# A change to a kernel

A Trainium2 kernel in raw Bass. Each change is traced through the code before it is run; then its result is given, and at the end why.

## The inputs

From the reference program:

~~~python
D_MODEL = 1024
BATCH = 1
SEQ = 256
DEPTH = 1
A_HEADS = 8
A_HEAD_DIM = 64
A_WIDTH = A_HEADS * A_HEAD_DIM
MOBA_BLOCK = 256
MOBA_TOPK = 3
MOBA_Q_CHUNK = 32
B_HEADS = 8
B_NOPE = 64
B_ROPE = 32
B_V = 64
B_WIDTH = B_HEADS * B_V
Q_LORA = 256
KV_LORA = 128
MLA_Q_BLOCK = 128
PEER_HEADS = 8
PEER_NKEYS = 128
PEER_EXPERTS = PEER_NKEYS * PEER_NKEYS
PEER_HALF = 128
PEER_QDIM = 2 * PEER_HALF
PEER_TOPK = 16
PEER_TOKEN_CHUNK = 128
ROPE_THETA = 10000.0
RMS_EPS = 1e-6
IN_WIDTHS = (A_WIDTH, A_WIDTH, A_WIDTH, Q_LORA, KV_LORA, B_ROPE, D_MODEL, D_MODEL)
IN_TOTAL = 3 * A_WIDTH + Q_LORA + KV_LORA + B_ROPE + 2 * D_MODEL
DEPTH_2 = 2
PLE_DIM = 256
N_EVEN = (DEPTH_2 + 1) // 2
N_ODD = DEPTH_2 // 2
A_WIDTH_2 = D_MODEL // 2
A_GROUPS = 4
A_GROUP_DIM = A_WIDTH_2 // A_GROUPS
A_CHUNK = 128
B_HEADS_2 = 4
B_HEAD_DIM = (D_MODEL // 2) // B_HEADS_2
B_WIDTH_2 = B_HEADS_2 * B_HEAD_DIM
B_CONV = 4
B_CHUNK = 64
C_HEADS = 8
C_HEAD_DIM = D_MODEL // (2 * C_HEADS)
Q_BLOCK = 128
def setup_inputs(seed=0):
    out = dict(first_inputs(seed))
    for name, value in second_inputs(seed + 1).items():
        if name != "x":
            out[name + "_2"] = value
    return out
def setup_inputs(seed=0):
    import zlib
    import numpy as np
    out = dict(_drawn_inputs(seed))
    spreads = {}
    factors = {'mix_norm_g': 7.725,
     'q_norm_g': 8.0,
     'kv_norm_g': 8.0,
     'ffn_norm_g': 26.08,
     'gmlp_v_gain_2': 3.643,
     'gdn_a_log_2': 3.092,
     'attn_q_gain_2': 2.991,
     'attn_k_gain_2': 3.301,
     'diff_lambda_2': 5.582,
     'ln_ple_2': 5.002}
    for name, (base, spread) in spreads.items():
        noise = np.random.default_rng([zlib.crc32(name.encode()), seed]).standard_normal(out[name].shape)
        drawn = base * np.exp(spread * noise) if base else spread * noise
        out[name] = __import__('jax').numpy.asarray(drawn.astype(out[name].dtype))
    for name, factor in factors.items():
        out[name] = (out[name] * factor).astype(out[name].dtype)
    return out
~~~

## The kernel

This version passes the check below. Parts that the changes do not touch are left out, as marked.

~~~python
from contextlib import ExitStack
import math
import numpy as np
import concourse.bass as bass
from concourse import mybir
F32 = mybir.dt.float32
F32R = mybir.dt.float32r
BF16 = mybir.dt.bfloat16
U32 = mybir.dt.uint32
I32 = mybir.dt.int32
ACT = mybir.ActivationFunctionType
ALU = mybir.AluOpType
AX_X = mybir.AxisListType.X
P = 128
SEQ, D = 256, 1024
NT = SEQ // P
KD = D // P
# ... lines 18 to 20 left out
A_H, A_DH = 8, 64
B_H, B_NOPE, B_ROPE, B_V = 8, 64, 32, 64
B_DK = B_NOPE + B_ROPE
# ... lines 24 to 38 left out
T_START, T_QUERY, T_EXPERTS, T_EVEN, T_MLP, T_PLE, T_ODD = 0, 1, 2, 3, (4, 7), (5, 8), 6
R_START, R_QUERY, R_LAST, R_EVEN, R_MLP, R_PLE, R_ODD = 0, 1, 2, 3, (4, 7), (5, 8), 6
# ... lines 41 to 51 left out
R_LAM = R_SG + 128
R_ALOG = R_LAM + 256
R_DT = R_ALOG + 4
R_ALL = R_DT + 4
N_FREQ = A_DH // 2 + B_ROPE // 2
ROWS_OVER = -(-R_ALL // SEQ)
def chunk_plan():
    plan, first = [], {}
    def rows(name, src, blocks, c0, width):
# ... lines 61 to 81 left out
    for layer in range(2):
# ... lines 83 to 95 left out
PLAN, FIRST = chunk_plan()
# ... lines 97 to 100 left out
QUAD = 4
# ... lines 102 to 126 left out
def share(semaphore, signals):
    base, shared = 0, {}
    for name, count in signals:
        shared[name] = (semaphore, base)
        base += count
    return shared
SHARED = {
# ... lines 134 to 140 stand in the diff
                       ("o1_T", 4)]),
    **share("fill_read_dve", [("qb_E", 4), ("y_E", 4), ("m_E", 4), ("pk_E", 2),
# ... lines 143 to 149 stand in the diff
    **share("small_dve", [("angles", 1), ("cn", 1), ("rope_a", 1), ("cT", 3), ("rope_q", 1),
                          ("rope_k", 1), ("rope_b", 2), ("y", 4), ("best", 1), ("picks", 1),
                          ("x_final", 4), ("sp", 2), ("g_ready", 1), ("k_map", 1),
                          ("q_map", 1), ("kb_map", 1), ("kd_factor", 1), ("y0", 1), ("oc", 2), ("lam_dots", 2),
                          ("o1", 2)]),
    **share("small_pool", [("l2_r", 1), ("v_mean", 1), ("vb", 1), ("v_r", 1), ("gv", 1), ("kd", 1),
                           ("dec_q", 1), ("zg", 1), ("o_r", 2),
                           ("o1_r", 4)]),
    **share("small_pe", [("gcT", 2), ("gcrow", 2), ("mix", 2)]),
}
def program(nc, ins, out):
    ctx = ExitStack()
    with ctx:
# ... lines 163 to 166 left out
        def sem(name):
            name = SHARED.get(name, (name, 0))[0]
            if name not in sems:
                sems[name] = ctx.enter_context(nc.semaphore(name))
            return sems[name]
        def upto(name, value):
            return value + SHARED.get(name, (name, 0))[1]
# ... lines 174 to 186 left out
        ident = small("ident", [P, P])
# ... lines 188 to 220 left out
        stat = small("stat", [P, 64])
        sq16 = small("sq16", [P, 16])
        sq32 = small("sq32", [P, 32])
# ... lines 224 to 229 left out
        r12 = sum1[:, 0, :]
        rsq = sum1[:, 1, :]
        def big(name, kb, shape, dtype=F32):
            assert kb * KB + 4 * int(np.prod(shape[1:])) <= 128 * KB, name
            return at(name, BIG + int(kb * KB), shape, dtype)
        X = big("X", 120, [P, NT, D])
# ... lines 236 to 280 left out
        rows = big("rows", 0, [P, R_ALL])
        hq_hi = big("hq_hi", 0, [P, KD, SEQ], F32R)
        hq_lo = big("hq_lo", 8, [P, KD, SEQ], F32R)
        RD = big("RD", 93, [P, NT, P])
# ... lines 285 to 332 left out
        O1 = big("O1", 73, [P, NT, D])
        SQ = big("SQ", 81, [P, NT, D])
        H_hi = big("H_hi", 33, [P, 2, SEQ], F32R)
        H_lo = big("H_lo", 35, [P, 2, SEQ], F32R)
        H_r = big("H_r", 37, [P, 2, SEQ])
        H_q = big("H_q", 39, [P, 2, SEQ])
# ... lines 339 to 345 stand in the diff
        x_spill = nc.dram_tensor("x_spill", [P, NT * D], F32).ap()
        acc = [ctx.enter_context(nc.psum_tensor(f"acc{i}", [P, 512], F32)) for i in range(4)]
        col = [ctx.enter_context(nc.psum_tensor(f"col{i}", [P, 512], F32)) for i in range(2)]
        mb = [ctx.enter_context(nc.psum_tensor(f"mb{i}", [P, 512], F32)) for i in range(2)]
        norm_banks = [col[0], col[1], mb[0], mb[1]]
        def banks_of(turn):
            return acc if turn == T_EXPERTS else norm_banks
        def gain_of(turn, k):
            n = 8 * GAINS.index(TURNS[turn]) + k
            return cols[:, n:n + 1]
        def have_rstd(eng, which, t=NT - 1):
            eng.wait_ge(sem("rstd"), NT * which + t + 1)
        iota_ps = acc[0][:, 0:P]
        first_ps = acc[0][:, P:P + SEQ]
# ... lines 360 to 365 stand in the diff
            if kind == "col":
                return ins[name][b]
# ... lines 368 to 383 left out
        def acc_full(eng, g, bank):
            if bank < 3:
                eng.wait_ge(sem("acc_full"), 3 * GROUPS.index(g) + bank + 1)
            else:
                used(eng, last_of[g])
# ... lines 389 to 391 left out
        def _(sp):
            sp.dma_start(X[:, 0, :], x_dram[:, 0, :]).then_inc(sem("x0_in"), 16)
            sp.dma_start(cols[:, :], ins["cols"]).then_inc(sem("cols_in"), 16)
            def load(j, src=None, i=0):
                s = j % RING
                use = j // RING + i
                if j >= RING:
                    sp.wait_ge(sem(f"hi{s}"), upto(f"hi{s}", use))
                    sp.wait_ge(sem(f"lo{s}"), upto(f"lo{s}", use))
                width = PLAN[j][4]
                sp.dma_start(w_raw[:, s, 0:width], src_of(j) if src is None else src).then_inc(
                    sem(f"raw{s}"), 16)
            j = 0
            while j < len(PLAN):
                if j == RING:
                    sp.dma_start(pos_i[:, :], ins["positions"]).then_inc(sem("pos_in"), 16)
                    sp.dma_start(rows_f[:, :], ins["freqs"].to_broadcast([P, N_FREQ])).then_inc(
                        sem("freq_in"), 16)
                if j == FIRST["query"] + 8:
                    sp.wait_ge(sem("ev_wout"), upto("ev_wout", 4))
                    sp.dma_start(x_spill, X[:, :, :]).then_inc(sem("x_spilled"), 16)
                    sp.dma_start(KST[:, :, :], ins["sub_keys"]).then_inc(sem("keys_in"), 16)
                if j == FIRST["zba"]:
                    used(sp, V0 + 1)
                    sp.wait_ge(sem("x_spilled"), 16)
                    sp.dma_start(XB[:, :, :], x_spill).then_inc(sem("x_back"), 16)
                    sp.wait_ge(sem("gate"), STEPS)
                    sp.dma_start(WST[:, :, :], ins["gmlp_w"]).then_inc(sem("wst_in"), 16)
                    sp.wait_ge(sem("W_lo"), ROWS_OVER)
                    sp.dma_start(rows[:, :], ins["rows"].to_broadcast([P, R_ALL])).then_inc(
                        sem("rows_in"), 16)
# ... lines 423 to 433 left out
            for b in range(4):
                t, c = b // 2, slice((b % 2) * 512, (b % 2 + 1) * 512)
                sp.wait_ge(sem("x_ple1"), upto("x_ple1", b + 1))
                sp.dma_start(out_dram[:, t, c], X[:, t, c]).then_inc(sem("stored"), 16)
            sp.wait_ge(sem("stored"), 64)
            sp.wait_ge(sem("x_spilled"), 16)
        @block.tensor
        def _(pe):
# ... lines 442 to 445 left out
            def row_chunk(j, i, hi, lo, first, last, freed=None, second_half=None):
                s = j % RING
                chunk_in(j, i)
                for t in range(NT):
                    if t and second_half:
                        second_half()
                    for n, (a, b) in enumerate(splits_of(j)):
# ... lines 453 to 458 left out
                        if last and 2 * t + n < 3:
                            m.then_inc(sem("acc_full"), 1)
                m.then_inc(sem(f"used{s}"), 1)
            def row_group(g, freed, hi=None, lo=None, blocks=None, norm=None, before=None,
                          stream=None):
                j0 = FIRST[g]
                hi = hi or (lambda k: lambda t: hT_hi[:, k, t * P:(t + 1) * P])
                lo = lo or (lambda k: lambda t: hT_lo[:, k, t * P:(t + 1) * P])
                count = last_of[g] - j0 + 1
                for k in range(count):
                    b = k if blocks is None else blocks[k]
                    if norm is not None:
                        block_in(norm, k)
                    if stream and b % 2 == 0:
                        pe.wait_ge(sem(stream + "_E"), upto(stream + "_E", b // 2 + 1))
                    if before and k == before[0]:
                        before[1]()
                    row_chunk(j0 + k, 0, hi(b), lo(b), k == 0, k == count - 1, freed)
# ... lines 477 to 489 left out
            def turn_part(turn, src, t, b):
                for kk in range(2):
                    k = 2 * b + kk
                    m = pe.transpose(banks_of(turn)[b][:, kk * SEQ + t * P:kk * SEQ + (t + 1) * P],
                                     src[:, t, k * P:(k + 1) * P], ident[:, :])
                if t == NT - 1:
                    m.then_inc(sem("xnT"), 1)
            def raw_T(turn, ev):
                for t in range(NT):
                    for b in range(4):
                        if b % 2 == 0:
# ... lines 501 to 507 stand in the diff
                        pe.wait_ge(sem(name + "_E"), upto(name + "_E", b + n0 - 1))
                    for c, src in parts:
                        rows_, n = src.shape[1], src.shape[0]
                        m = pe.transpose(mb[b % 2][0:rows_, c:c + n], src, ident[:, :])
                    m.then_inc(sem(name + "_T"), 1)
            pe.wait_ge(sem("ident"), 2)
# ... lines 514 to 629 left out
            def gates(s):
# ... lines 631 to 636 left out
                m.then_inc(sem("gate"), 1)
# ... lines 638 to 672 left out
            row_group("zba", "ev_v", norm=T_EVEN)
            pe.wait_ge(sem("ones"), 1)
            pe.wait_ge(sem("r_diag"), 1)
            for t in range(NT):
                m = mm(mb[0][:, t * P:(t + 1) * P], ones[:, :], RD[:, t, :], start=True, stop=True)
            m.then_inc(sem("r_row"), 1)
            for n in range(12):
                if n >= 2:
                    pe.wait_ge(sem("conv"), n - 1)
# ... lines 682 to 690 stand in the diff
                if t == 0:
                    pe.wait_ge(sem("g_ready"), upto("g_ready", 1))
                mm(mb[t][:, 0:G_H], masks[:, 2, :], stat[:, 16 + 4 * t:20 + 4 * t], start=True,
                   stop=True).then_inc(sem("gcT"), 1)
            for t in range(NT):
# ... lines 696 to 698 left out
                mm(acc[t][:, :], ones[:, :], DG[:, t, :, :].rearrange("p h f -> p (h f)"),
# ... lines 700 to 815 left out
            def gated_projection(layer):
                turn = T_PLE[layer]
                pe.wait_ge(sem("p_split"), layer + 1)
                row_group(f"ple{layer}", f"ev_mlp{layer}",
                          lambda k: lambda t: p_hi[:, k, t * P:(t + 1) * P],
                          lambda k: lambda t: p_lo[:, k, t * P:(t + 1) * P],
                          before=(1, lambda: raw_T(turn, f"ev_mlp{layer}")))
                row_group(f"gate{layer}", f"ev_ple{layer}", norm=turn)
            raw_T(T_MLP[0], "ev_out_e")
# ... lines 825 to 831 stand in the diff
            fills("qk1", [[(kk * SEQ + t * P, (Q1 if b < 4 else K1)[:, t, (2 * (b % 4) + kk) * P:
                                                                 (2 * (b % 4) + kk + 1) * P])
# ... lines 834 to 869 left out
        def _(act):
            f = nc.scalar.activation
            counts = {}
            def then(ins, name):
                counts[name] = counts.get(name, 0) + 1
                ins.then_inc(sem(name), 1)
                act.wait_ge(sem(name), upto(name, counts[name]))
            def split(j, i=0):
# ... lines 878 to 881 left out
                w = PLAN[j][4] if j < len(PLAN) else D
                f(w_hi[:, s, 0:w], w_raw[:, s, 0:w], ACT.Copy).then_inc(sem(f"hi{s}"), 1)
            done = [0]
            def split_to(j):
# ... lines 886 to 893 stand in the diff
                        f(junk[:, t, c], X[:, t, c], ACT.Square, scale=D ** -0.5,
                          accum_out=ss[:, t, h:h + 1]).then_inc(sem("ss"), 1)
            def turned(turn, dst=hT_hi, first=None):
                for k in range(KD):
                    if k % 2 == 0:
                        act.wait_ge(sem("xnT"), 4 * turn + k // 2 + 1)
                    f(dst[:, k, :], banks_of(turn)[k // 2][:, (k % 2) * SEQ:(k % 2 + 1) * SEQ],
                      ACT.Copy, scale=gain_of(turn, k)).then_inc(sem("hT_hi"), 1)
                    if first and k == 1:
                        first()
            def evacuate(g, dst, func, ev, which):
                have_rstd(act, which)
                for t in range(NT):
                    for n in range(2):
                        acc_full(act, g, 2 * t + n)
                        o = dst(t, n)
                        f(o, acc[2 * t + n][:, 0:o.shape[1]], func,
                          scale=rstd[:, t:t + 1]).then_inc(sem(ev), 1)
            halves = lambda m: lambda t, n: m[:, t, n * 512:(n + 1) * 512]
            def stream_hi(name, fills=range(4)):
                for b in fills:
                    act.wait_ge(sem(name + "_T"), upto(name + "_T", b + 1))
                    f(hT_hi[:, 2 * b:2 * b + 2, :].rearrange("p k s -> p (k s)"), mb[b % 2][:, :],
                      ACT.Copy).then_inc(sem(name + "_H"), 1)
            act.wait_ge(sem("eps"), 1)
            nc.scalar.dma_start(X[:, 1, :], x_dram[:, 1, :]).then_inc(sem("x1_in"), 16)
# ... lines 920 to 930 left out
            f(ang[:, :, :, :], ang[:, :, :, :], ACT.Sin).then_inc(sem("trig"), 1)
# ... lines 932 to 938 left out
            f(stat[:, 4:6], stat[:, 0:2], ACT.Sqrt, bias=epsc[:, 0:1], scale=1.0 / Q_LORA).then_inc(
                sem("crms"), 1)
            f(stat[:, 6:8], stat[:, 2:4], ACT.Sqrt, bias=epsc[:, 0:1], scale=1.0 / KV_LORA).then_inc(
                sem("crms"), 1)
# ... lines 943 to 947 left out
            for b in range(4):
                act.wait_ge(sem("qa_T"), upto("qa_T", b + 1))
                f(QTA[:, 2 * b:2 * b + 2, :].rearrange("p a s -> p (a s)"), mb[b % 2][:, :],
                  ACT.Copy).then_inc(sem("qa_E"), 1)
            for b in range(1, 8, 2):
                act.wait_ge(sem("qb_T"), upto("qb_T", b + 1))
                f(QTB[0:B_DK, 2 * b:2 * b + 2, :].rearrange("p a s -> p (a s)"), mb[1][0:B_DK, :],
                  ACT.Copy).then_inc(sem("qb_A"), 1)
            def copy_probs(u, dst, full, free, n, signal):
# ... lines 957 to 959 left out
                f(dst[:, n % 2, :], mb[n % 2][:, 0:3 * P], ACT.Copy).then_inc(sem(signal), 1)
            for u in range(A_H + B_H):
                scale = (A_DH if u < A_H else B_DK) ** -0.5
# ... lines 963 to 965 left out
                f(Pr[:, u % 2, 0:P], Sm[:, u % 2, 0:P], ACT.Exp, bias=mx[:, u, 0:1], scale=scale,
                  accum_out=sums[:, u, 0:1]).then_inc(sem("exp0"), 1)
                f(Pr[:, u % 2, P:3 * P], Sm[:, u % 2, P:3 * P], ACT.Exp, bias=mx[:, u, 1:2],
                  scale=scale, accum_out=sums[:, u, 1:2]).then_inc(sem("exp"), 1)
# ... lines 970 to 973 left out
            split_to(FIRST["br_b"] + 4)
# ... lines 975 to 982 stand in the diff
                if n == 4:
                    turned(T_EXPERTS)
                split_to(FIRST["query"] + n + 4)
                used(act, FIRST["query"] + n)
                f(QPT[:, n, :], col[n % 2][:, 0:SEQ], ACT.Copy).then_inc(sem("qp"), 1)
            for b in range(8):
                act.wait_ge(sem("scT"), b + 1)
                f(SC[:, b // 4, 4 * (b % 4):4 * (b % 4) + 4, :].rearrange("p a n -> p (a n)"),
                  mb[b % 2][:, :], ACT.Copy, scale=rstd[:, b // 4:b // 4 + 1]).then_inc(sem("sc"), 1)
# ... lines 992 to 1010 left out
            f(tk_bv[:, :, :, :], tk_bv[:, :, :, :], ACT.Exp).then_inc(sem("best_exp"), 1)
# ... lines 1012 to 1017 left out
            def first_hi(q):
                f(W0_hi[:, q, :], act_e[:, q, :], ACT.Copy).then_inc(sem("W_hi"), 1)
# ... lines 1020 to 1023 left out
            def gated_hi(r, q):
# ... lines 1025 to 1028 left out
                f(W_hi[:, q, :], act_e[:, c, :], ACT.Copy).then_inc(sem("W_hi"), 1)
# ... lines 1030 to 1035 left out
            v_round(0)
            with act.Fori(1, NKEYS // 4 - 1) as r:
# ... lines 1038 to 1072 stand in the diff
                for t in range(NT):
                    for h in range(G_H):
# ... lines 1075 to 1078 left out
            split_to(FIRST["uv"] + 8)
            for t in range(NT):
                acc_full(act, "uv", 2 * t)
                f(UV[:, t, 0:512], acc[2 * t][:, :], ACT.Gelu_apprx_tanh,
                  scale=r12[:, t:t + 1]).then_inc(sem("ev_uv"), 1)
                acc_full(act, "uv", 2 * t + 1)
                for g in range(M_G):
                    x = f(UV[:, t, 512 + g * P:512 + (g + 1) * P],
                          acc[2 * t + 1][:, g * P:(g + 1) * P], ACT.Gelu_apprx_tanh,
                          scale=r12[:, t:t + 1], accum_out=gsum[:, 4 * t + g:4 * t + g + 1])
                x.then_inc(sem("ev_uv"), 1)
            act.wait_ge(sem("gc"), 2)
            f(egc[:, :], gc[:, :], ACT.Exp).then_inc(sem("egc"), 1)
# ... lines 1092 to 1098 left out
            for t in range(NT):
                act.wait_ge(sem("gdiff"), 2 * t + 1)
                f(decA[:, t, :, :], decA[:, t, :, :], ACT.Exp, scale=-1.0).then_inc(sem("dec"), 1)
                act.wait_ge(sem("gdiff"), 2 * t + 2)
                f(decAT[:, t, :, :], decAT[:, t, :, :], ACT.Exp).then_inc(sem("dec"), 1)
                act.wait_ge(sem("glast"), t + 1)
                f(gl[:, 8 * t:8 * t + 8], gl[:, 8 * t:8 * t + 8], ACT.Exp).then_inc(sem("gl"), 1)
            act.wait_ge(sem("egc"), upto("egc", 1))
            def times_egc(dst, src, ready, name):
                act.wait_ge(sem(ready), upto(ready, 1))
                for t in range(NT):
                    for h in range(G_H):
                        x = f(dst[:, t, h, :], src[:, t, h, :], ACT.Copy,
                              scale=egc[:, 4 * t + h:4 * t + h + 1])
                x.then_inc(sem(name), 1)
            times_egc(QDt, Qt, "q_map", "qd")
            for n in range(1, 8, 2):
                act.wait_ge(sem("fT_T"), upto("fT_T", n + 1))
                f(fT[:, n % 4, n // 4, :, :].rearrange("p h d -> p (h d)"), mb[1][:, :],
                  ACT.Copy).then_inc(sem("fT_A"), 1)
# ... lines 1119 to 1121 left out
            for s, (result, _, _, _) in enumerate(SOLVE):
# ... lines 1123 to 1126 left out
                for t in range(NT):
                    if result in PLAIN:
                        n = NT * s + t
                        act.wait_ge(sem("sv"), n + 1)
                        f(plain[result][:, t, :, :].rearrange("p h f -> p (h f)"),
                          (acc + col)[n % 6][:, :], ACT.Copy).then_inc(sem("sv_A"), 1)
# ... lines 1133 to 1140 left out
            def mlp(layer):
# ... lines 1142 to 1152 left out
                split_to(j0 + 5)
                relu2(1, j0 + 1, 0, 1)
                split_to(j0 + MLP_SKIP + AHEAD)
# ... lines 1156 to 1159 left out
                        if q % 2 == 0:
                            relu2(2 * r + 2 + q // 2, j + q, r, (q // 2) % 2)
# ... lines 1162 to 1184 stand in the diff
                act.wait_ge(sem("qk_ss"), m + 1)
                f(sq32[:, :], sq32[:, :], ACT.Sqrt, bias=epsc[:, 0:1], scale=1.0 / C_DH).then_inc(
                    sem("qk_root"), 1)
            split_to(FIRST["out_o"] + 4)
# ... lines 1189 to 1197 left out
            for w in range(2 * C_H):
# ... lines 1199 to 1201 left out
                f(PR1[:, w % 4, 0:P], S1[:, w % 2, 0:P], ACT.Exp, bias=mx1[:, w, 0:1],
                  accum_out=sum1[:, w, 0:1]).then_inc(sem("exp1a"), 1)
                f(PR1[:, w % 4, P:3 * P], S1[:, w % 2, P:3 * P], ACT.Exp, bias=mx1[:, w, 1:2],
# ... lines 1205 to 1208 left out
                    squares1(0)
            copy_probs(0, PT1, "aT", "pv1", C_H - 1, "aT_E")
# ... lines 1211 to 1219 stand in the diff
        @block.gpsimd
        def _(pool):
            g = nc.gpsimd
            counts = {}
            def then(ins, name):
                counts[name] = counts.get(name, 0) + 1
                ins.then_inc(sem(name), 1)
                pool.wait_ge(sem(name), upto(name, counts[name]))
# ... lines 1228 to 1240 left out
            def rest(j, i=0):
# ... lines 1242 to 1246 left out
                g.tensor_tensor(w_lo[:, s, 0:w], w_raw[:, s, 0:w], w_hi[:, s, 0:w].bitcast(F32),
                                ALU.subtract).then_inc(sem(f"lo{s}"), 1)
            def block_masks():
                pool.wait_ge(sem("gate"), STEPS)
# ... lines 1251 to 1297 left out
            def delta_and_gmlp_maps():
                pool.wait_ge(sem("ev_uv"), upto("ev_uv", 4))
# ... lines 1300 to 1302 left out
                pool.wait_ge(sem("beta"), upto("beta", 1))
# ... lines 1304 to 1317 left out
                pool.wait_ge(sem("rows_in"), 16)
                g.tensor_tensor(UV[:, :, 512:1024], UV[:, :, 512:1024],
                                rows[:, R_VG:R_VG + 512].unsqueeze(1).to_broadcast([P, NT, 512]),
# ... lines 1321 to 1323 left out
                    sem("kd"), 1)
                pool.wait_ge(sem("dec"), 4)
# ... lines 1326 to 1332 stand in the diff
            norm_at = [FIRST[name] + 3 for name in ("qk", "query", "zba", "mlp0", "ple0", "q1", "mlp1",
                                                    "ple1")]
            j = 1
            while j < len(PLAN):
                if j in norm_at:
                    row_rstd()
                if j == FIRST["zba"] + 3:
                    have_rstd(pool, R_LAST)
                    g.tensor_scalar(r12, rstd[:, :], 1.0, None, ALU.mult).then_inc(sem("r1_kept"), 1)
                if j == FIRST["zba"] + 5:
# ... lines 1343 to 1345 left out
                    g.tensor_tensor(r12, r12, rstd[:, :], ALU.mult).then_inc(sem("r12"), 1)
# ... lines 1347 to 1385 left out
        def _(dve):
            v = nc.vector
            counts = {}
            def then(ins, name="dve"):
                counts[name] = counts.get(name, 0) + 1
                ins.then_inc(sem(name), 1)
                dve.wait_ge(sem(name), upto(name, counts[name]))
            def go(ins, name="dve"):
                counts[name] = counts.get(name, 0) + 1
                ins.then_inc(sem(name), 1)
            def over(ap, shape, axis):
                return ap.unsqueeze(axis).to_broadcast(shape)
# ... lines 1398 to 1404 left out
            def turned(turn, hi=hT_hi, lo=hT_lo, first=None):
                for k in range(KD):
                    if k % 2 == 0:
                        dve.wait_ge(sem("hT_hi"), KD * turn + k + 2)
                    v.scalar_tensor_tensor(
                        out=lo[:, k, :],
                        in0=banks_of(turn)[k // 2][:, (k % 2) * SEQ:(k % 2 + 1) * SEQ],
                        scalar=gain_of(turn, k), in1=hi[:, k, :].bitcast(F32),
                        op0=ALU.mult, op1=ALU.subtract).then_inc(sem("hT"), 1)
                    if first and k == 1:
                        first()
# ... lines 1416 to 1447 left out
                    x.then_inc(sem("ev_" + g), 1)
# ... lines 1449 to 1480 left out
            dve.wait_ge(sem("crms"), upto("crms", 2))
# ... lines 1482 to 1495 left out
            dve.wait_ge(sem("trig"), upto("trig", 1))
# ... lines 1497 to 1577 left out
            dve.wait_ge(sem("ev_wout"), upto("ev_wout", 4))
            dve.wait_ge(sem("iota"), 1)
            dve.wait_ge(sem("hT"), KD * (T_EXPERTS + 1))
# ... lines 1581 to 1619 left out
            dve.wait_ge(sem("best_exp"), upto("best_exp", 1))
# ... lines 1621 to 1628 left out
            def hot(s):
                if s >= 2:
                    dve.wait_ge(sem("gate"), s - 1)
# ... lines 1632 to 1634 left out
                v.tensor_tensor(is1, keys, over(i1T[:, tok], [P, QUAD, NKEYS], 2),
                                ALU.is_equal).then_inc(sem("hot1"), 1)
                v.tensor_tensor(hot2[:, s % 2, :, :], keys, over(i2T[:, tok], [P, QUAD, NKEYS], 2),
                                ALU.is_equal).then_inc(sem("hot2"), 1)
# ... lines 1639 to 1642 left out
            def apply_gates(s):
                dve.wait_ge(sem("gate"), s + 1)
                known = HALF + s
                tok = slice(QUAD * s, QUAD * s + QUAD)
                gate = mb[s % 2][:, :].rearrange("p (t c) -> p c t", t=QUAD)
                v.tensor_copy(act_e[:, known:NKEYS, tok], gate[:, known:NKEYS, :]).then_inc(
                    sem("gate_kept"), 1)
                e = act_e[:, 0:known, tok]
                v.tensor_tensor(e, gate[:, 0:known, :], e, ALU.mult).then_inc(sem("gated"), 1)
# ... lines 1652 to 1658 left out
            def gated_lo(c, q, hi=W_hi, lo=W_lo):
                dve.wait_ge(sem("W_hi"), c + 1)
                v.tensor_tensor(lo[:, q, :], act_e[:, c, :], hi[:, q, :].bitcast(F32),
                                ALU.subtract).then_inc(sem("W_lo"), 1)
# ... lines 1663 to 1674 left out
            def weight_lo(j, i):
# ... lines 1676 to 1678 left out
                v.tensor_tensor(w_lo[:, s, :], w_raw[:, s, :], w_hi[:, s, :].bitcast(F32),
                                ALU.subtract).then_inc(sem(f"lo{s}"), 1)
# ... lines 1681 to 1684 left out
            for q in range(4):
                if q < 2:
                    gated_lo(NKEYS - 2 + q, q + 2)
                weight_lo(V0 + q + AHEAD, NKEYS // 4 - 1)
            dve.wait_ge(sem("x_back"), 16)
            residual("v", XB)
            turned(T_EVEN)
            dve.wait_ge(sem("rows_in"), 16)
            for t in range(NT):
                have_rstd(dve, R_LAST, t)
                for h in range(2):
                    c = slice(h * 512, (h + 1) * 512)
                    v.scalar_tensor_tensor(
# ... lines 1698 to 1740 stand in the diff
                tap = [cols[:, C_CONV + 4 * n + j:C_CONV + 4 * n + j + 1] for j in range(4)]
                then(v.tensor_scalar(y, x[:, 0:SEQ], tap[3], None, ALU.mult))
                for back in range(1, 4):
# ... lines 1744 to 1749 stand in the diff
            def groups(m):
                return m[:, :, :, :].rearrange("p t h d -> p (t h) d")
            def scale_groups(dst, src, s, name="dve"):
                then(v.tensor_tensor(groups(dst), groups(src), over(s, [P, 8, P], 2), ALU.mult),
# ... lines 1754 to 1875 left out
            def mlp(layer):
                j0 = FIRST[f"mlp{layer}"]
                f0 = layer * D_FF // P
                def squares(blk, s):
# ... lines 1880 to 1882 left out
                    v.tensor_tensor(H_lo[:, s, :], H_q[:, s, :], H_hi[:, s, :].bitcast(F32),
                                    ALU.subtract).then_inc(sem("H"), 1)
# ... lines 1885 to 1894 left out
            def gated_projection(layer):
                turned(T_PLE[layer])
                evac(f"ple{layer}", half(G2))
                for b in range(5):
# ... lines 1899 to 1909 stand in the diff
            gated_projection(0)
            turned(T_ODD)
            dve.wait_ge(sem("causal"), 6)
            dve.wait_ge(sem("iota"), 4)
            for h in range(C_H):
                then(v.scalar_tensor_tensor(out=ALIBI[:, h, :], in0=dist[:, :],
                                            scalar=-2.0 ** (-8.0 * (h + 1) / C_H), in1=causal1[:, :],
                                            op0=ALU.mult, op1=ALU.add))
# ... lines 1918 to 1959 left out
            for h in range(C_H):
# ... lines 1961 to 1969 left out
                halves = ((0, P), (P, 3 * P))
# ... lines 1971 to 1990 left out
def kernel(**inputs):
# ... lines 1992 to 2044 left out
    ins = {k: nc.dram_tensor(f"in_{k}", x.shape, mybir.dt.from_np(x.dtype),
# ... lines 2046 to 2050 left out
~~~

## The check

Each version is built for the chip and then run in the instruction-level simulator with its race detector on. The run must end, and the outputs must be finite and agree with the reference within bounds. A version can fail by a data race, a semaphore race, a deadlock, NaN or inf, wrong values, a read of memory that it has not written, or a refusal by the build. The simulator fills memory that was never written with NaN and refuses most reads of bytes that still belong to an earlier tile.

## Change 1, to the kernel above

~~~diff
--- before.py
+++ after.py
@@ -134,7 +134,8 @@
     **share("acc_read_dve", [("ev_" + g, 4) for g in (
         "qk", "vc", "qup", "kvup", "br_a", "br_b", "wout", "v", "out_e", "mlp0", "ple0", "q1", "k1",
         "v1", "out_o", "mlp1", "ple1")]),
-    **share("acc_read_act", [("ev_" + g, 4) for g in ("ga", "gb", "zba", "uv", "gate0", "gate1")]),
+    **share("acc_read_act", [("ev_ga", 4), ("ev_gb", 4), ("ev_zba", 2), ("ev_uv", 4), ("ev_gate0", 4),
+                             ("ev_gate1", 4)]),
     **share("x_gated", [("x_ple0", 4), ("x_ple1", 4)]),
     **share("filled", [("c_T", 2), ("qa_T", 4), ("qb_T", 8), ("pT", 16), ("y_T", 4), ("m_T", 4),
                        ("pk_T", 2), ("tok_T", 6), ("fT_T", 8), ("oc_T", 4), ("qk1_T", 8), ("aT", 8),
@@ -143,7 +144,7 @@
                               ("tok_E", 6), ("fT_E", 4), ("oc_E", 4), ("qk1_E", 8), ("o1_E", 4)]),
     **share("fill_read_act", [("qa_E", 4), ("qb_A", 4), ("pT_E", 16), ("fT_A", 4), ("aT_E", 8)]),
     **share("stream_hi", [("y_H", 4), ("m_H", 4), ("oc_H", 4), ("o1_H", 4)]),
-    **share("small_act", [("trig", 1), ("crms", 2), ("best_exp", 1), ("beta", 2), ("sp_exp", 1),
+    **share("small_act", [("trig", 1), ("crms", 2), ("best_exp", 1), ("alog", 1), ("sp_exp", 1), ("beta", 1),
                           ("sp_ln", 1), ("l2_ss", 1), ("egc", 1), ("v_ss", 1), ("qd", 1),
                           ("kbe", 1), ("o_ss", 2),
                           ("lam_exp", 1), ("qk_root", 2), ("o1_ss", 4)]),
@@ -339,7 +340,6 @@
         p_raw = big("p_raw", 41, [P, 2, SEQ])
         p_hi = big("p_hi", 43, [P, 2, SEQ], F32R)
         p_lo = big("p_lo", 45, [P, 2, SEQ], F32R)
-        GT = big("GT", 89, [P, NT, D])
         G2 = big("G2", 81, [P, NT, D])
         x_dram = ins["x"].rearrange("(t p) d -> p t d", p=P)
         out_dram = out.rearrange("(t p) d -> p t d", p=P)
@@ -360,6 +360,9 @@
         index_ps = acc[1]
         is_ps = acc[1]
         gelu_ps = [acc[2], acc[3]]
+        ba = stat[:, 0:16].rearrange("p (t n) -> p t n", t=NT)
+        sp_x, sp_d, sp_r = stat[:, 40:48], sq32[:, 0:8], sq32[:, 16:24]
+        sp_a, sp_e, sp_u, sp_l, sp_low, sp_sum = (mb[1][:, 8 * i:8 * i + 8] for i in range(6))
         block = ctx.enter_context(nc.Block())
         def src_of(j):
             name, kind, b, c0, width = PLAN[j]
@@ -501,7 +504,7 @@
                             pe.wait_ge(sem(ev), upto(ev, 2 * t + b // 2 + 1))
                         turn_part(turn, X, t, b)
             def block_in(norm, k):
-                pe.wait_ge(sem("hT"), KD * norm + max(k, 1) + 1)
+                pe.wait_ge(sem("hT"), KD * norm + k + 1)
             def fills(name, banks, n0=0):
                 for b, parts in enumerate(banks):
                     if b + n0 >= 2:
@@ -682,9 +685,12 @@
                 col_chunk(FIRST["qkv_e"] + n, 0, n % 2)
             def token_major():
                 pe.wait_ge(sem("silu"), 12)
+                pe.wait_ge(sem("g_ready"), upto("g_ready", 1))
                 fills("tok", [[(h * P, QKVF[:, 4 * m + h, t * P:(t + 1) * P]) for h in range(G_H)]
                               for m in range(3) for t in range(NT)])
-            row_group("uv", "ev_zba", before=(2, token_major))
+            pe.wait_ge(sem("ba"), 2)
+            pe.wait_ge(sem("ev_zba"), upto("ev_zba", 2))
+            row_group("uv", None, before=(2, token_major))
             pe.wait_ge(sem("tok_E"), upto("tok_E", 6))
             pe.wait_ge(sem("ev_uv"), upto("ev_uv", 4))
             for t in range(NT):
@@ -825,7 +831,7 @@
             mlp(0, "ev_out_e")
             gated_projection(0)
             raw_T(T_ODD, "x_ple0")
-            row_group("q1", "ev_gate0", norm=T_ODD)
+            row_group("q1", "x_ple0", norm=T_ODD)
             row_group("k1", "ev_q1")
             row_group("v1", "ev_k1")
             pe.wait_ge(sem("qk1"), 2)
@@ -886,8 +892,8 @@
                 while done[0] < min(j, len(PLAN)):
                     split(done[0])
                     done[0] += 1
-            def norm(n, name):
-                for t in range(NT):
+            def row_squares(name, rows_):
+                for t in rows_:
                     for h in range(2):
                         act.wait_ge(sem(name), upto(name, 2 * t + h + 1))
                         c = slice(h * 512, (h + 1) * 512)
@@ -975,8 +981,9 @@
             split_to(FIRST["wout"] + 4)
             stream_hi("m")
             split_to(FIRST["query"] + 3)
-            norm(1, "ev_wout")
+            row_squares("ev_wout", (0,))
             turned(T_QUERY, hq_hi)
+            row_squares("ev_wout", (1,))
             have_rstd(act, R_QUERY)
             f(XN[:, 1, :], X[:, 1, :], ACT.Copy, scale=rstd[:, 1:2]).then_inc(sem("xn1"), 1)
             for n in range(16):
@@ -1038,35 +1045,39 @@
                 v_round(r)
             v_round(NKEYS // 4 - 1, count=2)
             done[0] = FIRST["zba"] + AHEAD
-            norm(2, "ev_v")
+            row_squares("ev_v", (0,))
             turned(T_EVEN)
-            split_to(FIRST["zba"] + 5)
-            norm(3, "x_final")
+            row_squares("ev_v", (1,))
+            split_to(FIRST["zba"] + 7)
+            row_squares("x_final", range(NT))
+            split_to(FIRST["qkv_e"] + 1)
+            act.wait_ge(sem("r12"), 1)
+            for t in range(NT):
+                x = f(RD[:, t, :], ident[:, :], ACT.Copy, scale=r12[:, t:t + 1])
+            x.then_inc(sem("r_diag"), 1)
             split_to(FIRST["qkv_e"] + 3)
-            act.wait_ge(sem("r12"), 1)
+            act.wait_ge(sem("rows_in"), 16)
+            f(stat[:, 60:64], rows[:, R_ALOG:R_ALOG + 4], ACT.Exp).then_inc(sem("alog"), 1)
+            for t in range(NT):
+                acc_full(act, "zba", 2 * t + 1)
+                f(stat[:, 8 * t:8 * t + 8], acc[2 * t + 1][:, 0:8], ACT.Copy,
+                  scale=r12[:, t:t + 1]).then_inc(sem("ba"), 1)
+            act.wait_ge(sem("sp"), upto("sp", 1))
+            f(sp_e, sp_e, ACT.Exp).then_inc(sem("sp_exp"), 1)
+            split_to(FIRST["qkv_e"] + 4)
+            act.wait_ge(sem("ba"), 2)
+            f(stat[:, 32:40].rearrange("p (t n) -> p t n", t=NT), ba[:, :, 0:4],
+              ACT.Sigmoid).then_inc(sem("beta"), 1)
             for t in range(NT):
                 acc_full(act, "zba", 2 * t)
                 f(Z[:, t, :], acc[2 * t][:, :], ACT.Silu, scale=r12[:, t:t + 1]).then_inc(
                     sem("ev_zba"), 1)
-                acc_full(act, "zba", 2 * t + 1)
-                f(stat[:, 8 * t:8 * t + 8], acc[2 * t + 1][:, 0:8], ACT.Copy,
-                  scale=r12[:, t:t + 1]).then_inc(sem("ev_zba"), 1)
             for n in range(12):
                 split_to(FIRST["qkv_e"] + n + 4)
-                if n == 2:
-                    act.wait_ge(sem("rows_in"), 16)
-                    act.wait_ge(sem("ev_zba"), upto("ev_zba", 4))
-                    ba = stat[:, 0:16].rearrange("p (t n) -> p t n", t=NT)
-                    f(stat[:, 32:40].rearrange("p (t n) -> p t n", t=NT), ba[:, :, 0:4],
-                      ACT.Sigmoid).then_inc(sem("beta"), 1)
-                    f(stat[:, 60:64], rows[:, R_ALOG:R_ALOG + 4], ACT.Exp).then_inc(sem("beta"), 1)
-                    act.wait_ge(sem("sp"), upto("sp", 1))
-                    f(stat[:, 48:56], stat[:, 48:56], ACT.Exp).then_inc(sem("sp_exp"), 1)
-                if n == 5:
-                    act.wait_ge(sem("sp"), upto("sp", 2))
-                    f(stat[:, 16:24], stat[:, 24:32], ACT.Ln).then_inc(sem("sp_ln"), 1)
                 act.wait_ge(sem("conv"), n + 1)
                 f(QKVF[:, n, :], QKVF[:, n, :], ACT.Silu).then_inc(sem("silu"), 1)
+            act.wait_ge(sem("sp"), upto("sp", 2))
+            f(sp_l, sp_u, ACT.Ln).then_inc(sem("sp_ln"), 1)
             split_to(FIRST["uv"] + 6)
             act.wait_ge(sem("tok_E"), upto("tok_E", 4))
             for m, (src, squares) in enumerate(((Qt, D0), (Kt, N2))):
@@ -1162,23 +1173,27 @@
                 done[0] = j + 4 * MLP_ROUNDS + AHEAD
             def gated_projection(layer):
                 split_to(FIRST[f"ple{layer}"] + 3)
-                norm(5 + 3 * layer, f"ev_mlp{layer}")
+                row_squares(f"ev_mlp{layer}", range(NT))
                 turned(T_PLE[layer])
                 split_to(FIRST[f"gate{layer}"] + KD + 3)
-                evacuate(f"gate{layer}", halves(GT), ACT.Sigmoid, f"ev_gate{layer}", R_PLE[layer])
+                evacuate(f"gate{layer}", lambda t, n: acc[2 * t + n][:, :], ACT.Sigmoid,
+                         f"ev_gate{layer}", R_PLE[layer])
             def per_layer_in(layer):
                 nc.scalar.dma_start(p_raw[:, :, :], ins["p"][layer]).then_inc(sem("p_in"), 16)
             split_to(FIRST["mlp0"] + 3)
-            norm(4, "ev_out_e")
+            row_squares("ev_out_e", (0,))
+            turned(T_MLP[0])
+            row_squares("ev_out_e", (1,))
             per_layer_in(0)
-            turned(T_MLP[0])
             mlp(0)
             gated_projection(0)
             split_to(FIRST["q1"] + 3)
-            norm(6, "x_ple0")
+            row_squares("x_ple0", (0,))
             turned(T_ODD)
+            split_to(FIRST["q1"] + 4)
+            row_squares("x_ple0", (1,))
             for m, nxt in enumerate(("k1", "v1")):
-                split_to(FIRST[nxt] + 4)
+                split_to(FIRST[nxt] + 7)
                 if m == 0:
                     act.wait_ge(sem("lam_dots"), upto("lam_dots", 2))
                     f(stat[:, 2:4], stat[:, 0:2], ACT.Exp).then_inc(sem("lam_exp"), 1)
@@ -1211,9 +1226,10 @@
             squares1(1)
             stream_hi("o1")
             split_to(FIRST["mlp1"] + 3)
-            norm(7, "ev_out_o")
+            row_squares("ev_out_o", (0,))
+            turned(T_MLP[1])
+            row_squares("ev_out_o", (1,))
             per_layer_in(1)
-            turned(T_MLP[1])
             mlp(1)
             gated_projection(1)
             split_to(len(PLAN))
@@ -1326,7 +1342,7 @@
                 g.tensor_tensor(heads(decQ), heads(decAT),
                                 masks[:, 2, :].unsqueeze(1).to_broadcast([P, 8, P]),
                                 ALU.mult).then_inc(sem("dec_q"), 1)
-                pool.wait_ge(sem("ev_zba"), upto("ev_zba", 4))
+                pool.wait_ge(sem("ev_zba"), upto("ev_zba", 2))
                 z = Z[:, :, :].rearrange("p t (h d) -> p (t h) d", d=P)
                 g.tensor_tensor(z, z, rows[:, R_OG:R_OG + P].unsqueeze(1).to_broadcast([P, 8, P]),
                                 ALU.mult).then_inc(sem("zg"), 1)
@@ -1698,43 +1714,28 @@
                         out=X[:, t, c], in0=X[:, t, c], scalar=rstd[:, t:t + 1],
                         in1=rows[:, R_FINAL + h * 512:R_FINAL + (h + 1) * 512], op0=ALU.mult,
                         op1=ALU.mult).then_inc(sem("x_final"), 1)
-            dve.wait_ge(sem("r12"), 1)
-            for t in range(NT):
-                i = v.tensor_scalar(RD[:, t, :], ident[:, :], r12[:, t:t + 1], None, ALU.mult)
-            i.then_inc(sem("r_diag"), 1)
             dve.wait_ge(sem("r_row"), 1)
             then(v.tensor_copy(RB[:, :], mb[0][:, 0:SEQ]))
             def th(ap):
                 return ap.rearrange("p (t h) -> p t h", t=NT)
-            ba = stat[:, 0:16].rearrange("p (t n) -> p t n", t=NT)
-            sp_x, sp_e, sp_u, sp_l = stat[:, 40:48], stat[:, 48:56], stat[:, 24:32], stat[:, 16:24]
-            d, low, r = sq32[:, 0:8], sq32[:, 8:16], sq32[:, 16:24]
+            dve.wait_ge(sem("ba"), 2)
+            then(v.tensor_copy(th(sp_a), ba[:, :, 4:8]))
+            then(v.tensor_tensor(th(sp_x), th(sp_a), over(rows[:, R_DT:R_DT + 4], [P, NT, 4], 1),
+                                 ALU.add))
+            then(v.tensor_scalar(sp_e, sp_x, -1.0, None, ALU.mult))
+            then(v.tensor_tensor(sp_e, sp_e, sp_x, ALU.min), "sp")
+            def softplus():
+                dve.wait_ge(sem("sp_exp"), upto("sp_exp", 1))
+                then(v.tensor_scalar(sp_u, sp_e, 1.0, None, ALU.add), "sp")
+                then(v.tensor_scalar(sp_d, sp_u, 1.0, None, ALU.subtract))
+                then(v.scalar_tensor_tensor(out=sp_low, in0=sp_d, scalar=0.0, in1=sp_e,
+                                            op0=ALU.is_equal, op1=ALU.mult))
+                then(v.tensor_scalar(sp_r, sp_d, 1e-30, None, ALU.max))
+                then(v.reciprocal(sp_r, sp_r))
+                then(v.tensor_tensor(sp_r, sp_r, sp_e, ALU.mult))
             for n in range(12):
                 if n == 2:
-                    dve.wait_ge(sem("ev_zba"), upto("ev_zba", 4))
-                    then(v.tensor_tensor(th(sp_x), ba[:, :, 4:8],
-                                         over(rows[:, R_DT:R_DT + 4], [P, NT, 4], 1), ALU.add))
-                    then(v.scalar_tensor_tensor(out=sp_e, in0=sp_x, scalar=-1.0, in1=sp_x,
-                                                op0=ALU.mult, op1=ALU.min), "sp")
-                if n == 4:
-                    dve.wait_ge(sem("sp_exp"), upto("sp_exp", 1))
-                    then(v.tensor_scalar(sp_u, sp_e, 1.0, None, ALU.add), "sp")
-                    then(v.tensor_scalar(d, sp_u, 1.0, None, ALU.subtract))
-                    then(v.scalar_tensor_tensor(out=low, in0=d, scalar=0.0, in1=sp_e,
-                                                op0=ALU.is_equal, op1=ALU.mult))
-                    then(v.tensor_scalar(r, d, 1e-30, None, ALU.max))
-                    then(v.reciprocal(r, r))
-                    then(v.tensor_tensor(r, r, sp_e, ALU.mult))
-                if n == 7:
-                    dve.wait_ge(sem("sp_ln"), upto("sp_ln", 1))
-                    then(v.tensor_tensor(r, r, sp_l, ALU.mult))
-                    then(v.tensor_tensor(r, r, low, ALU.add))
-                    then(v.scalar_tensor_tensor(out=r, in0=sp_x, scalar=0.0, in1=r, op0=ALU.max,
-                                                op1=ALU.add))
-                    dve.wait_ge(sem("beta"), upto("beta", 2))
-                    then(v.tensor_scalar(r, r, -1.0, None, ALU.mult))
-                    then(v.tensor_tensor(th(stat[:, 16:24]), th(r),
-                                         over(stat[:, 60:64], [P, NT, 4], 1), ALU.mult), "g_ready")
+                    softplus()
                 used(dve, FIRST["qkv_e"] + n)
                 y, x = QKVF[:, n, :], col[n % 2]
                 then(v.tensor_tensor(x[:, 0:SEQ], x[:, 0:SEQ], RB[:, :], ALU.mult))
@@ -1744,6 +1745,15 @@
                     then(v.scalar_tensor_tensor(out=y[:, back:], in0=x[:, 0:SEQ - back],
                                                 scalar=tap[3 - back], in1=y[:, back:], op0=ALU.mult,
                                                 op1=ALU.add), "conv" if back == 3 else "dve")
+            dve.wait_ge(sem("sp_ln"), upto("sp_ln", 1))
+            then(v.tensor_tensor(sp_r, sp_r, sp_l, ALU.mult))
+            then(v.tensor_tensor(sp_sum, sp_r, sp_low, ALU.add))
+            then(v.scalar_tensor_tensor(out=sp_sum, in0=sp_x, scalar=0.0, in1=sp_sum, op0=ALU.max,
+                                        op1=ALU.add))
+            dve.wait_ge(sem("alog"), upto("alog", 1))
+            then(v.tensor_scalar(sp_sum, sp_sum, -1.0, None, ALU.mult))
+            then(v.tensor_tensor(th(stat[:, 16:24]), th(sp_sum),
+                                 over(stat[:, 60:64], [P, NT, 4], 1), ALU.mult), "g_ready")
             copies("tok", [m[:, t, :, :].rearrange("p h d -> p (h d)") for m in (Qt, Kt, Vt)
                            for t in range(NT)])
             dve.wait_ge(sem("masks"), 20)
@@ -1899,11 +1909,11 @@
                     if b < 4:
                         dve.wait_ge(sem(f"ev_gate{layer}"), upto(f"ev_gate{layer}", b + 1))
                         t, c = b // 2, slice((b % 2) * 512, (b % 2 + 1) * 512)
-                        go(v.tensor_tensor(G2[:, t, c], G2[:, t, c], GT[:, t, c], ALU.mult))
+                        go(v.tensor_tensor(acc[b][:, :], G2[:, t, c], acc[b][:, :], ALU.mult))
                     if b:
                         dve.wait_ge(sem("dve"), counts["dve"] - (b < 4))
                         t, c = (b - 1) // 2, slice(((b - 1) % 2) * 512, ((b - 1) % 2 + 1) * 512)
-                        v.tensor_tensor(X[:, t, c], X[:, t, c], G2[:, t, c], ALU.add).then_inc(
+                        v.tensor_tensor(X[:, t, c], acc[b - 1][:, :], X[:, t, c], ALU.add).then_inc(
                             sem(f"x_ple{layer}"), 1)
             turned(T_MLP[0])
             mlp(0)
~~~

### Trace

1. Hunks in order.
- `SHARED`: `ev_zba` 4→2. `beta` 2→1, moved behind new `alog` and `sp_exp`.
- `GT` is dropped. `ba` and the `sp_*` views are now defined here, six of them in `mb[1]` columns 0:48.
- `block_in`: `max(k, 1)`→`k`.
- `token_major` waits on `g_ready`. `uv` gets `freed=None` behind two explicit waits. `q1` is freed by `x_ple0`.
- `norm` becomes `row_squares`, with row 1 often moved after `turned`.
- ACT's even-layer head: `RD` on ACT, new semaphore `ba`, softplus steps, prefetch depths.
- Gate sigmoid in place in `acc`. `per_layer_in` later. `k1`/`v1` prefetch +4→+7.
- Pool waits `ev_zba` 2. DVE softplus is rewritten. The gate product runs in `acc`.

2. Shared counts. `small_act` runs trig 1, crms 3, best_exp 4, alog 5, sp_exp 6, beta 7, sp_ln 8. The old sum 4+2+1+1 was also 8, so `l2_ss` and later bases stay. ACT issues `alog`, then `sp_exp`, then `beta`, then `sp_ln` after the conv loop, which matches the table. Pool's `upto("beta", 1)` is 7, and DVE's `upto("alog", 1)` is 5. `acc_read_act`: ga 4, gb 8, zba 10, uv 14, gate0 18, gate1 22. ACT issues two `ev_zba`, from `Z` only. The visible waits use 2. `ba` is unshared, two increments, waited at 2.

3. `block_in`. Could PE at k=0 read `hT_lo` block 0 early? DVE at k=0 waits `KD * turn + 2` on `hT_hi`, then writes lo[0] and raises `hT` to `KD*turn+1`. So that value implies hi[0] and lo[0] are both written. At k=7 it is `KD*norm+8`, as before. PE's matmuls go to `acc`, while these turns read `norm_banks`, so no bank is shared.

4. `RD` moves from DVE to ACT. Could it now overwrite bytes that DVE still reads near 93 KB? ACT waits `r12`. Pool raises that after the even-turn rstd, which needs the squares of `x_final`, and ACT takes the last of those only after DVE's fourth `x_final`. DVE's residual and `turned(T_EVEN)` come earlier in its queue. The diagonal is therefore behind the same work as before. The increment sits on the second copy; ScalarE is a strict FIFO by the Trainium skill (PSUM page), so both rows are covered.

5. Does ACT's new order wait in a circle? `split_to(FIRST["zba"] + 7)` splits through zba+6 before the final squares. Pool stops at zba+5 for the even rstd, having supplied lo through zba+4. Splitting zba+6 needs `used` of zba+6−RING. RING's value is not printed, but any ring of two or more needs no chunk past zba+4. Pool's zba+3 stop needs `ev_v` row 1, which ACT squares before this split. After `x_final`, pool passes zba+5 and zba drains.

6. Next ACT waits `acc_full`, copies `ba`, and waits `sp` 1. DVE reaches `sp` after `r_row` and `ba`; `r_row` needs zba complete and `r_diag`, both already supplied. PE can start the first qkv chunks, whose hi parts were split through qkv_e+2. DVE at n=2 needs `sp_exp`, issued before the conv waits. For n=0, 2 and 11 ACT waits `conv` 1, 3 and 12 and gives `silu`. After 12, ACT's Ln needs `sp` 2, given at DVE's n=2. PE's token step needs `g_ready`, which needs only Ln and `alog`. No cycle.

7. `mb[1]` ownership. Earlier contents were even-turn transposes. ACT and DVE finished them before `x_final`, and PE's `r_row` writes only `mb[0]`. DVE's `sp_a`, `sp_e` precede `sp` 1; ACT's Exp follows it; DVE returns on `sp_exp`. After raising `sp` 2 DVE still reads `sp_e` at n=2, while Ln reads `sp_u`: can the two engines meet in the bank? Ln is behind `conv` 12, issued by DVE after all of softplus. Then DVE waits `sp_ln`. The first token fill into `mb[1]` is behind `g_ready`, after the last read of `sp_sum`. These engines do not overlap there.

8. Operand check. The Trainium skill (PSUM page) says a Vector instruction may take only one tensor input from PSUM. `sp_e`×`sp_x`, `sp_d`×`sp_e`, `sp_r`×`sp_l`, `sp_r`+`sp_low`, `sp_x`×`sp_sum` and `sp_sum`×`stat` each pair one PSUM view with SBUF; all writes are fp32. `sp_a` is written before its read. The algebra stays min(x,−x), exp, 1+e, log correction, max(x,0), negation, times exp(alog).

9. `uv` bank release. With `freed` None, the `acc[0]`/`acc[2]` reads are covered by `ev_zba` 2 and `acc[1]`/`acc[3]` by `ba` 2, both waited by PE first. The parameter's default in `row_chunk` is already None.

10. Gate product. ACT writes sigmoid into `acc[b]` and signals; DVE waits b+1, then writes `G2*acc[b]` back, one PSUM input. At b=1 the wait is count−1, which covers product 0; at b=4 it is the full count. `X` then adds `acc[b-1]`, one PSUM input. PE's next writer, `q1`, is freed by `x_ple0`, raised by those final reads. Stale `ev_gate0` release is gone as required. `GT` has no remaining printed reader.

11. Deferred row 1 squares. `turned` already needs both rows through `raw_T`, so no new dependency arises there. `x_final` overwrites X rows only after `R_LAST` rstd; the visible order puts ACT's row 1 squares ahead of it. At query, pool's +3 stop needs row 1, and ACT reaches it before asking for chunk query+3. `q1`: splitting q1+3 needs at most a chunk pool has passed. The address of `junk` is left out, so its overlap with a lo buffer being written concurrently cannot be checked.

12. `split_to(FIRST[nxt] + 7)`: could k1's prefetch wait on DVE, which waits on `qk_root`? k1+6 may need PE in k1, freed by `ev_q1`. The order of DVE's evacuation against `qk_ss` is left out; a sum over q's squares needs that evacuation first, so `ev_q1` does not need the root. `per_layer_in` now follows both square rows, so `p_raw` loads no earlier than before.

13. Forecast: the visible counts, banks and operands agree. The riskiest new access is the softplus scratch in `mb[1]`, closed by `pe.wait_ge(sem("g_ready"), upto("g_ready", 1))` and by Ln standing behind `conv` 12. Remaining doubt lies with `junk` after `turned`. A pass is the likelier result.

Verdict before the run: it passes the check (chance of passing: 79 in 100).

### Result

The version failed with a data race.

~~~text
PsumBankConflict: PSUM bank conflict (core 0): PE WRITE(col0) and the earlier DVE READ(col0) both use PSUM bank 4, partitions 0-31, and nothing orders them: the earlier instruction is DVE instruction #190 and engine PE is only synchronized with DVE instructions through #189.
Prior Instruction I-10914 : DVE TensorScalarPtr out=[dt.float32r@hq_lo_140_set+256:[[2048, 128], [1, 256]]] in=[dt.float32@col0_set+256:[[512, 128], [1, 256]], dt.float32@cols_56_set+9:[[127, 128], [1, 1]], dt.float32@hq_hi_139_set+256:[[2048, 128], [1, 256]]] op0=AluOpType.mult reverse0=False op1=AluOpType.subtract reverse1=False apply_transpose=False is_tensor_scalar_addr=False is_scalar_tensor_tensor=True is_tensor_tensor_scan=False negate_second_output=False  update:S[hT]++1
Current Instruction I-2010 :  PE Matmult wait:S[hT]>=9 out=[dt.float32@col0_set:[[512, 128], [1, 256]]] in=[dt.float32r@hq_hi_139_set:[[2048, 128], [1, 256]], dt.float32r@w_hi_50_set+3072:[[4096, 128], [1, 128]]] start_tensor_calc=True stop_tensor_calc=False tile_size=(128, 128) tile_position=(0, 0) 
~~~

## Trying a fix

Step 3 examined this wait, but wrongly placed every matmul in `acc`. The message has PE matmul I-2010 write `col0` at `S[hT]>=9`, which is `KD * T_QUERY + 1`. DVE instruction #190 is the block 1 step of `turned(T_QUERY, ...)`: it writes `hq_lo+256` and reads `col0+256`. PE is synchronized only through #189, the block 0 step. `banks_of(turn)[k // 2]` puts blocks 0 and 1 in one bank, and the query projection writes `col[n % 2]`, so its first matmul needs both reads finished. The changed line is `KD * norm + k + 1`. The repair here makes k=0 wait for the second increment, 10, as `max(k, 1)` did. Mending `block_in` also covers other callers; the MLP's left-out column chunks likely share the hazard. The printed row groups with `norm` write `acc`, and for them the restored wait is only stricter.

~~~diff
--- before.py
+++ after.py
@@ -505,5 +505,5 @@
                         turn_part(turn, X, t, b)
             def block_in(norm, k):
-                pe.wait_ge(sem("hT"), KD * norm + k + 1)
+                pe.wait_ge(sem("hT"), KD * norm + max(k, 1) + 1)
             def fills(name, banks, n0=0):
                 for b, parts in enumerate(banks):
~~~

At k=0 PE now waits for `hT` 10, so DVE has finished both `col0` reads; DVE waited for both ACT copies before them, so ACT is covered too. The wait depends on nothing that PE's first matmul supplies, and it changes no count or space. The run stopped early, so later parts of the change are untested: `junk` written after `turned`, scratch in `mb[1]`, and the deeper prefetch. Those leave the main doubt. Chance of passing: 74 in 100.

The patched version failed with a data race.

~~~text
RaceCondition: Single-core race (core 0)
WRITE(hT_lo_53) without proper synchronization with prior op READ(XB_137) which is DVE instruction #1133, but this WRITE is only synchronized with DVE instructions through #1132.
Prior Instruction I-12449 : DVE TensorTensor wait:S[used2]>=81 out=[dt.float32@X_92_set+1536:[[2048, 128], [1, 512]]] in=[dt.float32@acc3_set:[[512, 128], [1, 512]], dt.float32@XB_137_set+1536:[[2048, 128], [1, 512]]] op=AluOpType.add  update:S[acc_read_dve]++1
[cut]
~~~

### A second try, on top of the first

The first fault, on `col0`, is gone and another that it hid shows. The message is cut before it names the writer. Its prior instruction, DVE #1133, adds `acc3` to `XB_137+1536`: the fourth `ev_v` residual. The write to `hT_lo_53` is ordered only through #1132, the third. That fits one of DVE's low blocks in `turned(T_EVEN)`. `raw_T` waits for count 3 before row 1's first two banks; `xnT` then lets ACT write high blocks, and `hT_hi` lets DVE go on. Queue order alone does not protect the read. Before the change, `norm(2, "ev_v")` made ACT wait for 4 ahead of `turned`. Moving row 1's squares lost that. `XB` likely overlaps `hT_lo`, since their addresses are left out. A wait for 4 on ACT covers its own writes and, through `hT_hi`, DVE's. Other residuals of deferred turns show no such printed operand.

~~~diff
--- before.py
+++ after.py
@@ -1047,4 +1047,5 @@
             done[0] = FIRST["zba"] + AHEAD
             row_squares("ev_v", (0,))
+            act.wait_ge(sem("ev_v"), upto("ev_v", 4))
             turned(T_EVEN)
             row_squares("ev_v", (1,))
~~~

ACT cannot signal a high block of `T_EVEN` before the last `XB` read has ended, so DVE's low writes are ordered behind it too. DVE raises the fourth `ev_v` before it enters `turned(T_EVEN)`, so no circle arises, and the old order held the same wait. Row 1's squares stay deferred. The deferred `junk` writes, the `mb[1]` softplus scratch, the in-place gate product and the deeper prefetch are still unproven and could each hide a further fault. Chance of passing: 66 in 100.

The patched version passed the check.

The run confirms that both reported races are gone; the patched version was not run on a chip. The patch orders both pairs. The second message pairs a write of `hT_lo` with a read of `XB`, so the two share bytes, though their addresses are left out; that the writer is DVE's `turned(T_EVEN)` is inferred, since the message is cut before it names the writer. The patch gives up the lowered `block_in` count for every caller, though the printed row groups writing `acc` did not need the restored floor for their banks, and ACT's start on `turned(T_EVEN)` before `ev_v` 4. The first line was run without the second and failed by the second race; the second was not run without the first. No further printed place needs mending.

## Why change 1 failed

The Trainium skill's PSUM page decides the first fault: a TensorE write and a VectorE read on one bank and quadrant at once raise `PSUM_COLLISION`, and the read mostly returns wrong data. Disjoint columns do not help. Before the change the floor in `max(k, 1)` kept PE out until both blocks of the bank had been read. A chip can raise that error and give wrong results when the two overlap.

The second fault is one of reused bytes: an engine's write needs a wait or an explicit drain that covers the last read of what they held. If the writer is DVE, as the printed code suggests, the checker did not accept the order of one queue in its place; whether a chip would return wrong data for that read followed by a write on one engine is not shown here. Before the change that wait came by way of ACT, which took all four `ev_v` counts in its squares before it gave any high block.

The trace in hindsight. Step 3 examined the right line and closed it wrongly: "PE's matmuls go to `acc`, while these turns read `norm_banks`, so no bank is shared." It fits the row groups `zba`, the gates and `q1`, but not query. ACT's printed `f(QPT[:, n, :], col[n % 2][:, 0:SEQ], ACT.Copy)` after `used(act, FIRST["query"] + n)` shows PE's results in `col`, and `norm_banks = [col[0], col[1], mb[0], mb[1]]` stands in print. Step 3 checked that block 0's operands were written, not what `max(k, 1)` protected.

Step 11 took `turned` to need both rows through `raw_T`, "so no new dependency arises there". Both rows are needed, but not all four counts: `2 * t + b // 2 + 1` is 3 for row 1's first two banks. The squares that moved had carried the fourth. The step followed the data that the squares read, not the order that their waits gave to later writes. The addresses of `hT_lo` and `XB` are left out, so before the run their overlap could only be suspected.

Step 13's "banks ... agree" inherits the first error, and its doubt about `junk` pointed elsewhere. The recount of shared semaphores and the one-PSUM-input check hold in the patched version, which passed.

To carry over. When a PE wait is lowered by a count, list for each caller the PSUM bank its matmuls write and every block still being read from that bank; disjoint columns of one bank do not separate the engines. When work that waits is moved later, list what its waits ordered for the writes that now come first.
